# A change to a kernel

A Trainium2 kernel in Tile. Each change is traced through the code before it is run; then its result is given, and at the end why.

## The inputs

From the reference program:

~~~python
D_MODEL = 2048
BATCH = 1
SEQ = 256
DEPTH = 2
DEC_BATCH = 1
DEC_SEQ = 64
PAST_LEN = 512
CHUNK = 64
N_EVEN = (DEPTH + 1) // 2
N_ODD = DEPTH // 2
MLA_HEADS = 8
Q_RANK = 512
KV_RANK = 512
NOPE_DIM = 128
ROPE_DIM = 64
V_DIM = 128
ROPE_THETA = 10000.0
MLA_SCALE = (NOPE_DIM + ROPE_DIM) ** -0.5
MLA_QBLK = 128
MASK_NEG = -1e30
POOL_WINDOWS = (2, 4, 8, 16)
POOL_GROUPS = len(POOL_WINDOWS)
POOL_WIDTH = D_MODEL - MLA_HEADS * V_DIM
POOL_GROUP_DIM = POOL_WIDTH // POOL_GROUPS
POOL_KEEP = max(POOL_WINDOWS) - 1
IN_EVEN = Q_RANK + KV_RANK + ROPE_DIM + POOL_WIDTH
C_HEADS = 16
HEAD_F = 128
HEAD_I = D_MODEL // C_HEADS
C_FDIM = C_HEADS * HEAD_F
C_IDIM = C_HEADS * HEAD_I
IN_ODD = 2 * C_FDIM + 2 * C_IDIM
HGRN_BLK = 32
F_MIN = 1e-30
D_FF = 5632
CONV_W = 3
EPS = 1e-6
kernel_name = "mla_pool_hgrn2_convffn_stream_step"
F32 = jnp.float32
~~~

The reference program's inputs, by name, type and shape:

~~~text
x_prompt: float32 [1, 256, 2048]
x_sample: float32 [1, 64, 2048]
cache_mla_latent: float32 [1, 1, 512, 512]
cache_mla_krope: float32 [1, 1, 512, 64]
state_pool: float32 [1, 1, 15, 1024]
state_hgrn: float32 [1, 1, 16, 128, 128]
state_ffn_conv: float32 [2, 1, 2, 11264]
g_mix: float32 [2, 2048]
g_ffn: float32 [2, 2048]
g_final: float32 [2048]
w_in_a: float32 [1, 2048, 2112]
g_qa: float32 [1, 512]
w_qb: float32 [1, 512, 1536]
g_kva: float32 [1, 512]
w_uk: float32 [1, 512, 8, 128]
w_uv: float32 [1, 512, 8, 128]
w_pool: float32 [1, 4, 256, 256]
pool_scale: float32 [1, 1024]
w_out_a: float32 [1, 2048, 2048]
w_in_c: float32 [1, 2048, 8192]
lb_param: float32 [1, 2048]
g_onorm: float32 [1, 128]
w_out_c: float32 [1, 2048, 2048]
w_up: float32 [2, 2048, 11264]
conv_w: float32 [2, 3, 11264]
conv_b: float32 [2, 11264]
w_down: float32 [2, 5632, 2048]
~~~

## The kernel

This version passes the check below. Parts that the changes do not touch are left out, as marked.

~~~python
import numpy as np
import concourse.bacc as bacc
import concourse.bass as bass
import concourse.tile as tile
from concourse import mybir
from concourse.bass_utils import run_bass_kernel_spmd
F32 = mybir.dt.float32
F32R = mybir.dt.float32r
U8 = mybir.dt.uint8
AF = mybir.ActivationFunctionType
ALU = mybir.AluOpType
AX = mybir.AxisListType
P = 128
D = 2048
KD = D // P
LP, LS = 256, 64
T = LP + LS
PAST = 512
NKEY = T + PAST
DFF = 5632
MFF = DFF // P
QF = 11
NQ = MFF // QF
HEADS = 8
RD = 64
SCALE = (128 + RD) ** -0.5
CHEADS = 16
EPS = 1e-6
F_MIN = 1e-30
WINDOWS = (2, 4, 8, 16)
KEEP = 15
SUB = 8
CH = 8
RAW = 4
AHEAD = 3
NTILES = 6160
V_MIX, V_FFN, V_FIN, V_QA, V_KVA, V_PS, V_LB, V_ON, V_CNT, NV = 0, 32, 64, 80, 84, 88, 96, 112, 113, 129
LEVELS = (1, 2, 4, 8, 16, 32, 64)
class Trunk:
    def __init__(self, nc, tc, io):
        self.nc, self.tc, self.io = nc, tc, io
        self.order = []
        self.uid = 0
        self.pending = []
        self.bgs = []
        self.next_hi = self.next_lo = 0
    def name(self, s="t"):
        self.uid += 1
        return f"{s}{self.uid}"
    def psum(self):
        return self.ps.tile([P, 512], F32, tag="ps", name=self.name("ps"))
    def quad(self, dt=F32):
        return self.qp.tile([P, 4, T], dt, tag="q", name=self.name("q"))
    def tmp(self, tag, shape, dt=F32, bufs=2, pool=None):
        return (pool or self.tp).tile(shape, dt, tag=tag, bufs=bufs, name=self.name(tag))
    def load_chunk(self, c):
        if c * CH >= NTILES:
            return
        t = self.wp.tile([P, CH, P], F32, tag="raw", bufs=RAW, name=self.name("raw"))
        self.nc.sync.dma_start(t, self.io["w"][c].rearrange("p (t m) -> p t m", t=CH))
        self.raw[c] = t
    def split_hi(self, s):
        per = CH // SUB
        c, o = s // per, (s % per) * SUB
        hi = self.wp.tile([P, SUB, P], F32R, tag="whi", bufs=AHEAD + 1, name=self.name("whi"))
        self.nc.scalar.copy(hi, self.raw[c][:, o:o + SUB])
        self.whl[s] = [hi, None]
    def split_lo(self, s):
        per = CH // SUB
        c, o = s // per, (s % per) * SUB
        lo = self.wp.tile([P, SUB, P], F32R, tag="wlo", bufs=AHEAD + 1, name=self.name("wlo"))
        self.nc.vector.tensor_tensor(lo, self.raw[c][:, o:o + SUB], self.whl[s][0].bitcast(F32), op=ALU.subtract)
        self.whl[s][1] = lo
        if o + SUB == CH:
            del self.raw[c]
            self.load_chunk(c + RAW)
    def start_stream(self):
        self.raw, self.whl = {}, {}
        for c in range(RAW):
            self.load_chunk(c)
    def split_ahead(self, hi, lo):
        last = NTILES // SUB - 1
        while self.next_hi <= min(hi, last):
            self.split_hi(self.next_hi)
            self.next_hi += 1
        while self.next_lo <= min(lo, last):
            self.split_lo(self.next_lo)
            self.next_lo += 1
    def next_w(self, key, k, m):
        n = len(self.order)
        self.order.append((key, k, m))
        s, i = divmod(n, SUB)
        if i == 0:
            self.whl.pop(s - 1, None)
            self.split_ahead(s + AHEAD, s + AHEAD - 1)
        if i == 5:
            self.split_ahead(-1, s + AHEAD)
        hi, lo = self.whl[s]
        return hi[:, i], lo[:, i]
    def later(self, tiles, fn):
        self.pending.append([tiles, fn])
    def flush(self):
        while self.pending:
            todo, self.pending = self.pending, []
            for _, fn in todo:
                fn()
    def tick(self):
        for e in self.pending:
            e[0] -= 1
        due = [e for e in self.pending if e[0] <= 0]
        if due:
            self.pending = [e for e in self.pending if e[0] > 0]
            for e in due:
                e[1]()
        for e in list(self.bgs):
            e[1] -= 1
            if e[1] <= 0:
                self.step_bg(e)
    def add_bg(self, gen, delay):
        self.bgs.append([gen, delay])
    def step_bg(self, e):
        try:
            e[1] = next(e[0])
        except StopIteration:
            self.bgs.remove(e)
    def drain_bg(self):
        while self.bgs:
            self.step_bg(self.bgs[0])
    def mm(self, acc, key, k, m, xs, first, last):
        wh, wl = self.next_w(key, k, m)
        xh, xl = xs
        t = self.nc.tensor
        t.matmul(acc, wh, xh, start=first, stop=False)
        t.matmul(acc, wh, xl, start=False, stop=False)
        t.matmul(acc, wl, xh, start=False, stop=last)
        self.tick()
    def gemm(self, key, ms, ks, xs, evac, first=1, rest=1, tail=0, on_k=None, before=None):
        groups = [ms[:first]]
        i = first
        while i < len(ms):
            groups.append(ms[i:i + rest])
            i += rest
        for gi, g in enumerate(groups):
            accs = [self.psum()[:, :T] for _ in g]
            if gi == 0 and tail:
                steps = [(j, k) for j in range(len(g)) for k in ks[:-tail]]
                steps += [(j, k) for j in range(len(g)) for k in ks[-tail:]]
            else:
                steps = [(j, k) for k in ks for j in range(len(g))]
            for j, k in steps:
                if gi == 0 and on_k is not None and j == 0:
                    on_k(k)
                self.mm(accs[j], key, k, g[j], xs(k), k == ks[0], k == ks[-1])
            if gi == 0 and before is not None:
                before()
            for j, m in enumerate(g):
                evac(m, accs[j])
    def split_scaled(self, hi, lo, src, g, wait=0):
        self.nc.scalar.activation(hi, src, AF.Copy, scale=g)
        self.soon(wait, lambda: self.nc.vector.scalar_tensor_tensor(
            lo, src, g, hi.bitcast(F32), op0=ALU.mult, op1=ALU.subtract))
    def split_plain(self, hi, lo, src, wait=0):
        self.nc.scalar.copy(hi, src)
        self.soon(wait, lambda: self.nc.vector.tensor_tensor(lo, src, hi.bitcast(F32), op=ALU.subtract))
    def soon(self, wait, fn):
        if wait:
            self.later(wait, fn)
        else:
            fn()
    def new_ssq(self):
        return self.cp.tile([P, T], F32, tag="ssq", bufs=2, name=self.name("ssq"))
    def add_sq(self, ssq, src, first, wait=0):
        nc = self.nc
        if first:
            nc.scalar.activation(ssq, src, AF.Square)
        else:
            sq = self.cp.tile([P, T], F32, tag="sq", bufs=2, name=self.name("sq"))
            nc.scalar.activation(sq, src, AF.Square)
            self.soon(wait, lambda: nc.vector.tensor_add(ssq, ssq, sq))
    def std(self, ssq, n):
        p = self.psum()[:, :T]
        self.nc.tensor.matmul(p, self.ones, ssq, start=True, stop=True)
        std = self.cp.tile([P, T], F32, tag="std", bufs=1, name=self.name("std"))
        self.nc.scalar.activation(std, p, AF.Sqrt, bias=self.eps, scale=1.0 / n)
        return std
    def rstd(self, std, tag="rstd", bufs=2):
        r = self.cp.tile([P, T], F32, tag=tag, bufs=bufs, name=self.name(tag))
        self.nc.vector.reciprocal(r, std)
        return r
    def vec(self, i):
        return self.vecs[:, i:i + 1]
    def xt(self, k):
        return self.x[k // 4][:, k % 4]
    def begin_norm(self, gbase):
        self.xh = [self.quad(F32R) for _ in range(4)]
        self.xl = [self.quad(F32R) for _ in range(4)]
        self.ssq = self.new_ssq()
        self.gbase = gbase
    def prep(self, k, wait=2):
        src = self.xt(k)
        self.split_scaled(self.xh[k // 4][:, k % 4], self.xl[k // 4][:, k % 4], src, self.vec(self.gbase + k), wait)
        self.add_sq(self.ssq, src, k == 0, wait)
    def end_norm(self):
        std = self.std(self.ssq, D)
        def end():
            self.r = self.rstd(std)
        self.later(3, end)
    def spread(self, held, evac, start=4, step=4):
        self.later(start, self.end_norm)
        for i, (m, acc) in enumerate(held):
            self.later(start + 7 + step * i, lambda m=m, acc=acc: evac(m, acc))
    def xs(self, k):
        return self.xh[k // 4][:, k % 4], self.xl[k // 4][:, k % 4]
    def add_x(self, m, acc):
        self.nc.vector.tensor_add(self.xt(m), acc, self.xt(m))
    def run(self):
        nc, tc, io = self.nc, self.tc, self.io
        with (
            tc.tile_pool(name="cp", bufs=1) as self.cp,
            tc.tile_pool(name="wp", bufs=1) as self.wp,
            tc.tile_pool(name="qp", bufs=20) as self.qp,
            tc.tile_pool(name="ps", bufs=8, space=bass.MemoryType.PSUM) as self.ps,
        ):
            cp = self.cp
            self.vecs = cp.tile([P, NV], F32, name="vecs")
# ... lines 226 to 231 left out
            self.mats = cp.tile([P, 3, P], F32, name="mats")
            nc.gpsimd.dma_start(self.mats, io["mats"])
            self.ones, self.ident, self.perm = (self.mats[:, i] for i in range(3))
            self.eps = cp.tile([P, 1], F32, name="eps")
# ... lines 236 to 242 left out
    def layer0(self):
        nc, tc, io = self.nc, self.tc, self.io
        with tc.tile_pool(name="l0", bufs=1) as self.tp:
            tp = self.tp
            self.latT = tp.tile([P, 4, NKEY], F32, name="latT")
            self.kpe = tp.tile([P, NKEY], F32, name="kpe")
            self.latn = tp.tile([P, 7, 512], F32, name="latn")
            self.rope = tp.tile([P, 2, T], F32, name="rope")
# ... lines 251 to 256 left out
            with tc.tile_pool(name="l0a", bufs=1) as self.sp:
                ys = self.project()
                self.flush()
            with tc.tile_pool(name="l0b", bufs=1) as self.sp:
                self.attention(ys)
    def project(self):
        nc, io = self.nc, self.io
        poolst = self.sp.tile([P, 8, KEEP], F32, name="poolst")
        poolout = self.sp.tile([P, 8, 2, KEEP], F32, name="poolout")
# ... lines 266 to 271 left out
        def on_k(k):
            if k + 3 < KD:
                self.prep(k + 3)
        ckv = self.quad()
        st = {}
        def evac_kv(m, acc):
            if m == 0:
                st["ssq"] = self.new_ssq()
            nc.vector.tensor_tensor(ckv[:, m], acc, self.r, op=ALU.mult)
            self.add_sq(st["ssq"], ckv[:, m], m == 0, 2)
        pre = []
# ... lines 283 to 285 left out
        def evac_rope(m, acc):
            kr = self.tmp("kr", [P, T], bufs=1)
            nc.vector.tensor_tensor(kr, acc, self.r, op=ALU.mult)
            self.later(4, lambda: self.rotate(kr, [(self.kpe[:, :T], slice(0, P))]))
            self.later(8, lambda: nc.gpsimd.dma_start(io["o_kpe"], self.kpe[:RD, :T]))
        self.gemm("rope", [0], list(range(KD)), self.xs, evac_rope)
        def lat_std():
            st["std"] = self.std(st["ssq"], 512)
        def lat_norm():
            rkv = self.rstd(st["std"], tag="rkv", bufs=1)
            for m in range(4):
                nc.vector.scalar_tensor_tensor(
                    self.latT[:, m, :T], ckv[:, m], self.vec(V_KVA + m), rkv, op0=ALU.mult, op1=ALU.mult)
            nc.gpsimd.dma_start(io["o_lat"], self.latT[:, :, :T])
        def lat_tr(i, n):
            p = self.psum()
            for m in range(4):
                nc.tensor.transpose(p[:, m * P:(m + 1) * P], self.latT[:, m, i * P:(i + 1) * P], self.ident)
            nc.scalar.copy(self.latn[:n, i], p[:n])
# ... lines 305 to 309 left out
        sq = {}
        def evac_q(m, acc):
            if m == 0:
                sq["ssq"] = self.new_ssq()
                sq["h"], sq["l"] = self.quad(F32R), self.quad(F32R)
            nc.vector.tensor_tensor(cq[:, m], acc, self.r, op=ALU.mult)
            self.add_sq(sq["ssq"], cq[:, m], m == 0, 2)
            self.split_scaled(sq["h"][:, m], sq["l"][:, m], cq[:, m], self.vec(V_QA + m), 2)
        self.gemm("q", list(range(4)), list(range(KD)), self.xs, evac_q)
        def q_std():
            sq["std"] = self.std(sq["ssq"], 512)
        def q_norm():
            self.rq = self.rstd(sq["std"], tag="rq", bufs=1)
# ... lines 323 to 327 left out
        NE = KEEP + LP + KEEP + LS
# ... lines 329 to 356 left out
        def evac_p(m, acc):
            self.split_scaled(yh[m // 4][:, m % 4], yl[m // 4][:, m % 4], acc, self.vec(V_PS + m))
# ... lines 359 to 362 left out
        def ys(k):
            k -= 8
            return yh[k // 4][:, k % 4], yl[k // 4][:, k % 4]
# ... lines 366 to 374 left out
        for dst, rows in outs:
# ... lines 376 to 380 left out
    def attention(self, yp):
        nc, tc, io = self.nc, self.tc, self.io
        def pool_half(a, b, **kw):
            self.gemm("wo_a", list(range(a, b)), list(range(8, 16)), yp, self.add_x, **kw)
        pool_half(0, 6, first=2, tail=2)
# ... lines 386 to 393 left out
        tiles = [(u, i, min(P, n - i * P)) for u, n in ((4, 576), (0, 64), (1, 128), (2, 192), (3, 256))
                 for i in range(-(-n // P))]
        qn = self.qn
        def part_a(j):
            s = {}
            qt = self.quad(F32R).rearrange("p (a h) t -> p a h t", a=2)
            def evac_n(m, acc):
                q = self.tmp("qn", [P, T], pool=self.sp)
                nc.vector.tensor_tensor(q, acc, self.rq, op=ALU.mult)
                self.split_plain(qt[:, 0, m % 2], qt[:, 1, m % 2], q)
            def evac_r(m, acc):
                kr = self.tmp("kr", [P, T], bufs=1)
                nc.vector.tensor_tensor(kr, acc, self.rq, op=ALU.mult)
                b = bd[j % 2]
                self.later(5, lambda: self.rotate(
                    kr, [(b[0:64, :, 0:64], slice(0, 64)), (b[64:128, :, 64:128], slice(64, 128))]))
# ... lines 410 to 414 left out
            for hh in range(2):
                h = 2 * j + hh
                def evac_l(m, acc, hh=hh):
                    dst = ql[m // 2][:, m % 2, :, hh]
                    src = acc.rearrange("p (c q) -> p c q", q=64)
                    if m % 2:
                        nc.scalar.copy(dst, src)
                    else:
                        nc.vector.tensor_copy(dst, src)
# ... lines 424 to 429 left out
            def norm(u, v, o, n):
                if u == 4:
                    nc.vector.tensor_add(v[:, 4:5], v[:, 4:5], v[:, 5:6])
                nc.vector.reciprocal(v[:, 6:7], v[:, 4:5])
                nc.vector.tensor_scalar_mul(pq[:, o:o + n], pq[:, o:o + n], v[:, 6:7])
# ... lines 435 to 458 left out
        def part_d(j, pq):
            pt = self.tmp("pt", [P, len(tiles), P], bufs=1, pool=self.sp)
            for b in range(0, len(tiles), 4):
                g = tiles[b:b + 4]
                p = self.psum()
                for i, (u, kt, n) in enumerate(g):
                    o = off[u] + kt * P
                    nc.tensor.transpose(p[:, i * P:(i + 1) * P], pq[:, o:o + P], self.ident)
                nc.vector.tensor_copy(pt[:, b:b + len(g)], p[:, :len(g) * P].rearrange("p (i q) -> p i q", q=P))
            return pt
        def part_e(j, pt):
            oh = [self.quad(F32R) for _ in range(2)]
            ol = [self.quad(F32R) for _ in range(2)]
            finish = lambda: None
            for u in units:
                mine = [(i, kt, n) for i, (uu, kt, n) in enumerate(tiles) if uu == u]
                p = self.psum()
                for r in range(4):
                    for x, (i, kt, n) in enumerate(mine):
                        rows, lt = slice(0, n), (2 + kt if u == 4 else kt)
                        nc.tensor.matmul(p[:, r * P:(r + 1) * P], self.latn[rows, lt, r * P:(r + 1) * P],
                                         pt[rows, i], start=x == 0, stop=x == len(mine) - 1)
                pv = p.rearrange("p (r h q) -> p r h q", r=4, h=2)
                parts = [(t[:, :, u * 64:(u + 1) * 64] for t in (oh[hh], ol[hh])) for hh in range(2)]
                parts = [(hh, *x) for hh, x in enumerate(parts)]
                for hh, dh, dl in parts:
                    nc.scalar.copy(dh, pv[:, :, hh])
                finish()
                def finish(parts=parts, pv=pv):
                    for hh, dh, dl in parts:
                        nc.vector.tensor_tensor(dl, pv[:, :, hh], dh.bitcast(F32), op=ALU.subtract)
            finish()
            return oh, ol
        def part_f(j, o):
            for hh in range(2):
                h = 2 * j + hh
                def evac(m, acc, h=h):
                    self.split_plain(yh[h // 4][:, h % 4], yl[h // 4][:, h % 4], acc)
                self.gemm(f"uv{h}", [0], list(range(4)), lambda k, hh=hh: (o[0][hh][:, k], o[1][hh][:, k]), evac)
        ql = part_a(0)
        pool_half(6, 10)
        pq = part_b(0, ql)
        pool_half(10, 12)
        prev = None
        for j in range(4):
            ql = part_a(j + 1) if j < 3 else None
            pt = part_d(j, pq)
            if j == 0:
                pool_half(12, KD)
            if prev is not None:
                part_f(j - 1, prev)
            if j < 3:
                pq = part_b(j + 1, ql)
            prev = part_e(j, pt)
        ys = lambda k: (yh[k // 4][:, k % 4], yl[k // 4][:, k % 4])
        accs = [self.psum()[:, :T] for _ in range(4)]
        for k in range(6):
            for m in range(4):
                self.mm(accs[m], "wo_a", k, m, ys(k), k == 0, False)
        part_f(3, prev)
        self.begin_norm(V_FFN)
        def evac(m, acc):
            self.add_x(m, acc)
            self.prep(m)
        acc4 = self.psum()[:, :T]
        for k in range(6):
            self.mm(acc4, "wo_a", k, 4, ys(k), k == 0, False)
        for m in range(4):
            for k in (6, 7):
                self.mm(accs[m], "wo_a", k, m, ys(k), False, k == 7)
            evac(m, accs[m])
        for k in (6, 7):
            self.mm(acc4, "wo_a", k, 4, ys(k), False, k == 7)
        evac(4, acc4)
        self.gemm("wo_a", list(range(5, KD)), list(range(8)), ys, evac)
        self.flush()
    def ffn(self, l, next_g):
        nc, tc, io = self.nc, self.tc, self.io
        with tc.tile_pool(name=f"ffn{l}", bufs=1) as self.tp:
            cw = self.tp.tile([P, 2 * MFF, 6], F32, name=self.name("cw"))
            nc.gpsimd.dma_start(cw, io["conv"][l])
            cs = self.tp.tile([P, 2 * MFF, 2, 2], F32, name=self.name("cs"))
            NE = 4 + T
            held = {}
            def conv(m, acc):
                hx = self.tmp("hx", [P, NE], bufs=4)
                nc.gpsimd.memset(hx[:, 0:2], 0.0)
                nc.gpsimd.tensor_copy(hx[:, 2 + LP:4 + LP], cw[:, m, 4:6])
                nc.vector.tensor_tensor(hx[:, 2:2 + LP], acc[:, :LP], self.r[:, :LP], op=ALU.mult)
                nc.vector.tensor_tensor(hx[:, 4 + LP:], acc[:, LP:], self.r[:, LP:], op=ALU.mult)
                nc.gpsimd.tensor_copy(cs[:, m, 0], hx[:, LP:LP + 2])
                nc.gpsimd.tensor_copy(cs[:, m, 1], hx[:, NE - 2:])
                c = self.tmp("c", [P, NE - 2], bufs=4)
                nc.scalar.activation(c, hx[:, 2:], AF.Identity, bias=cw[:, m, 3:4], scale=cw[:, m, 2:3])
                return hx, c
            def taps(m, hx, c):
                nc.vector.scalar_tensor_tensor(c, hx[:, 1:NE - 1], cw[:, m, 1:2], c, op0=ALU.mult, op1=ALU.add)
                nc.vector.scalar_tensor_tensor(c, hx[:, :NE - 2], cw[:, m, 0:1], c, op0=ALU.mult, op1=ALU.add)
            def evac_up(m, acc):
                hx, c = conv(m, acc)
                def rest_a():
                    taps(m, hx, c)
                    s = self.tmp("sa", [P, NE - 2])
                    nc.scalar.activation(s, c, AF.Silu)
                    held[m] = s
                def rest_b(uh=uh, ul=ul):
                    taps(m, hx, c)
                    s = held.pop(m - MFF)
                    u = self.tmp("u", [P, T])
                    nc.vector.tensor_tensor(u[:, :LP], s[:, :LP], c[:, :LP], op=ALU.mult)
                    nc.vector.tensor_tensor(u[:, LP:], s[:, LP + 2:], c[:, LP + 2:], op=ALU.mult)
                    i = (m - MFF) % QF
                    self.split_plain(uh[i // 4][:, i % 4], ul[i // 4][:, i % 4], u, 2)
                self.later(2, rest_a if m < MFF else rest_b)
            for q in range(NQ):
                uh = [self.quad(F32R) for _ in range(3)]
                ul = [self.quad(F32R) for _ in range(3)]
                ms = [m for j in range(QF) for m in (q * QF + j, MFF + q * QF + j)]
                if q == 0:
                    pre = []
                    def hold(m, acc):
                        pre.append((m, acc))
                    self.gemm(f"up{l}", ms[:4], list(range(KD)), self.xs, hold, first=4)
                    self.spread(pre, evac_up)
                    self.gemm(f"up{l}", ms[4:], list(range(KD)), self.xs, evac_up)
                else:
                    self.gemm(f"up{l}", ms, list(range(KD)), self.xs, evac_up)
                last = q == NQ - 1
                if last:
                    nc.gpsimd.dma_start(io["o_conv"][l], cs)
                    if next_g is not None:
                        self.begin_norm(next_g)
                    else:
                        self.ssq = self.new_ssq()
                def evac_down(m, acc):
                    self.add_x(m, acc)
                    if last:
                        if next_g is not None:
                            self.prep(m)
                        else:
                            self.add_sq(self.ssq, self.xt(m), m == 0)
                us = lambda k, q=q: (uh[(k - q * QF) // 4][:, (k - q * QF) % 4],
                                     ul[(k - q * QF) // 4][:, (k - q * QF) % 4])
                self.gemm(f"down{l}", list(range(KD)), list(range(q * QF, (q + 1) * QF)), us, evac_down,
                          first=2, tail=1)
            self.flush()
    def layer1(self):
        nc, tc, io = self.nc, self.tc, self.io
        with tc.tile_pool(name="l1", bufs=1) as self.tp:
            tp = self.tp
            self.masks = tp.tile([P, 8, T], U8, name="masks")
            for i in range(8):
                t = self.tmp("ht", [P, T])
                nc.gpsimd.dma_start(t, io["masks"][i])
                nc.gpsimd.tensor_copy(self.masks[:, i], t)
            lbs = tp.tile([P, 4, CHEADS], F32, name="lbs")
            lb, oml = lbs[:, 0], lbs[:, 1]
            e, rs = lbs[:, 2], lbs[:, 3]
            src = self.vecs[:, V_LB:V_LB + CHEADS]
            nc.vector.tensor_sub(e, src, src)
            nc.scalar.activation(e, e, AF.Exp)
            nc.vector.reciprocal(rs, e)
            nc.vector.tensor_mul(rs, e, rs)
            nc.vector.tensor_sub(lb, rs, rs)
            nc.vector.tensor_scalar(lb, lb, 0.0, 1.0, op0=ALU.max, op1=ALU.min)
            nc.vector.tensor_scalar(oml, lb, -1.0, 1.0, op0=ALU.mult, op1=ALU.add)
            self.oh = [self.quad(F32R) for _ in range(4)]
            self.ol = [self.quad(F32R) for _ in range(4)]
            cur = {}
            def evac(i, acc):
                h, kind = divmod(i, 4)
                d = cur[h]
                t = self.tmp("hv" if kind == 1 else "ht", [P, T], bufs=2)
                nc.vector.tensor_tensor(t, acc, self.r, op=ALU.mult)
                if kind == 1:
                    d["v"] = t
                    return
                s = self.tmp("hs", [P, T], bufs=2)
                nc.scalar.activation(s, t, AF.Sigmoid)
                def rest_f():
                    nc.vector.tensor_scalar(t, s, oml[:, h:h + 1], lb[:, h:h + 1], op0=ALU.mult, op1=ALU.add)
                    d["f"] = self.tmp("hf", [P, T], bufs=2)
                    d["k"] = self.tmp("hk", [P, T], bufs=3)
                    nc.vector.tensor_scalar_max(d["f"], t, F_MIN)
                    nc.vector.tensor_scalar(d["k"], t, -1.0, 1.0, op0=ALU.mult, op1=ALU.add)
                def rest_qg():
                    n = "hq" if kind == 2 else "hg"
                    d[n] = self.tmp(n, [P, T], bufs=kind)
                    nc.vector.tensor_tensor(d[n], t, s, op=ALU.mult)
                self.later(4, rest_qg if kind else rest_f)
            ks = list(range(KD))
            for h in range(CHEADS):
                cur[h] = {}
                ms = [4 * h + i for i in range(4)]
                if h == 0:
                    pre = []
                    self.gemm("in_c", ms, ks, self.xs, lambda m, acc: pre.append((m, acc)), first=4)
                    self.spread(pre, evac)
                else:
                    self.gemm("in_c", ms, ks, self.xs, evac)
                self.add_bg(self.hgrn(h, cur[h]), 32 if h == 0 else 10)
            ys = lambda k: (self.oh[k // 4][:, k % 4], self.ol[k // 4][:, k % 4])
            self.gemm("wo_c", list(range(KD)), list(range(8)), ys, self.add_x)
            self.drain_bg()
            self.begin_norm(V_FFN + KD)
            def evac2(m, acc):
                self.add_x(m, acc)
                self.prep(m)
            self.gemm("wo_c", list(range(KD)), list(range(8, 16)), ys, evac2)
            self.flush()
    def hgrn(self, h, d):
        nc, io = self.nc, self.io
        q, k, f, v, g = d["hq"], d["k"], d["f"], d["v"], d["hg"]
        s0 = self.tmp("s0", [P, P], bufs=2)
        nc.gpsimd.dma_start(s0, io["s0"][h])
        WIN = ((0, 0, P), (P, P, P), (LP, LP - LS, LS))
        at = self.tmp("at", [P, T], bufs=2)
        nc.gpsimd.memset(at, 0.0)
        vt = self.tmp("vt", [P, 3, P], bufs=2)
        kt = self.tmp("kt", [P, 3, P], bufs=1)
        def turn(src, dst):
            p = self.psum()
            for i, (_, w, _) in enumerate(WIN):
                nc.tensor.transpose(p[:, i * P:(i + 1) * P], src[:, w:w + P], self.ident)
            nc.scalar.copy(dst, p[:, :3 * P].rearrange("p (i c) -> p i c", c=P))
        def level(kk, qq, n):
            p = self.psum()[:, :T]
            for c, w, m in WIN[:n]:
                nc.tensor.matmul(p[:, c:c + m], kk[:, w:w + P], qq[:, c:c + m], start=True, stop=True)
            return p
        def place(i, p, n):
            e = WIN[n - 1][0] + WIN[n - 1][2]
            nc.vector.copy_predicated(at[:, :e], self.masks[:, i, :e], p[:, :e])
        p = level(k, q, 3)
        q1 = self.tmp("hq1", [P, T], bufs=2)
        nc.vector.tensor_tensor(q1, q, f, op=ALU.mult)
        q = q1
        yield 2
        place(0, p, 3)
        turn(v, vt)
        yield 4
        tot = f
        for i, hb in enumerate(LEVELS):
            n = 2 if hb == 64 else 3
            e = LP if hb == 64 else T
            p = level(k, q, n)
            yield 2
            qv = q[:, :e].rearrange("p (b two h) -> p b two h", two=2, h=hb)
            kv = k[:, :e].rearrange("p (b two h) -> p b two h", two=2, h=hb)
            nb = e // (2 * hb)
            tv = tot[:, :2 * nb].rearrange("p (b two) -> p b two", two=2)
            nc.vector.tensor_tensor(qv[:, :, 1], qv[:, :, 1], tv[:, :, 0:1].to_broadcast([P, nb, hb]), op=ALU.mult)
            nc.vector.tensor_tensor(kv[:, :, 0], kv[:, :, 0], tv[:, :, 1:2].to_broadcast([P, nb, hb]), op=ALU.mult)
            nt = self.tmp(f"tot{hb}", [P, nb], bufs=2 if hb >= 32 else 1)
            nc.vector.tensor_tensor(nt, tv[:, :, 0], tv[:, :, 1], op=ALU.mult)
            place(i + 1, p, n)
            if hb == 32:
                tot_s = nt[:, 4:5]
            tot = nt
            yield 4
        turn(k, kt)
        yield 5
        st = self.psum()
        nc.tensor.matmul(st[:, 0:P], kt[:, 0], vt[:, 0], start=True, stop=True)
        nc.tensor.matmul(st[:, P:2 * P], kt[:, 1], vt[:, 1], start=True, stop=True)
        nc.tensor.matmul(st[:, 2 * P:3 * P], kt[LS:, 2], vt[LS:, 2], start=True, stop=True)
        s1 = self.tmp("s1", [P, P])
        so = self.tmp("so", [P, 2, P])
        nc.scalar.copy(s1, st[:, 0:P])
        yield 2
        nc.vector.scalar_tensor_tensor(so[:, 0], s1, tot[:, 1:2], st[:, P:2 * P], op0=ALU.mult, op1=ALU.add)
        nc.vector.scalar_tensor_tensor(so[:, 1], s0, tot_s, st[:, 2 * P:3 * P], op0=ALU.mult, op1=ALU.add)
        nc.gpsimd.dma_start(io["o_hgrn"][h], so)
        yield 3
        o = self.psum()[:, :T]
        nc.tensor.matmul(o[:, :P], vt[:, 0], at[:, :P], start=True, stop=True)
        nc.tensor.matmul(o[:, P:LP], vt[:, 1], at[:, P:LP], start=True, stop=False)
        nc.tensor.matmul(o[:, P:LP], s1, q[:, P:LP], start=False, stop=True)
        nc.tensor.matmul(o[:, LP:], vt[LS:, 2], at[LS:, LP:], start=True, stop=False)
        nc.tensor.matmul(o[:, LP:], s0, q[:, LP:], start=False, stop=True)
        sq = self.tmp("osq", [P, T], bufs=1)
        ob = self.tmp("ob", [P, T], bufs=1)
        nc.scalar.activation(sq, o, AF.Square)
        yield 2
        nc.vector.tensor_copy(ob, o)
        yield 3
        std = self.std(sq, P)
        yield 5
        r = self.rstd(std, tag="ro", bufs=1)
        nc.vector.tensor_tensor(ob, ob, r, op=ALU.mult)
        nc.vector.scalar_tensor_tensor(ob, ob, self.vec(V_ON), g, op0=ALU.mult, op1=ALU.mult)
        hi, lo = self.oh[h // 4][:, h % 4], self.ol[h // 4][:, h % 4]
        nc.scalar.copy(hi, ob)
        yield 3
        nc.vector.tensor_tensor(lo, ob, hi.bitcast(F32), op=ALU.subtract)
    def final(self):
        nc, io = self.nc, self.io
        r = self.rstd(self.std(self.ssq, D))
        for i in range(4):
            for j in range(4):
                nc.vector.scalar_tensor_tensor(
                    self.x[i][:, j], self.x[i][:, j], self.vec(V_FIN + 4 * i + j), r, op0=ALU.mult, op1=ALU.mult)
            nc.sync.dma_start(io["o_y"][i], self.x[i])
def constants():
    mats = np.zeros((P, 3, P), np.float32)
    mats[:, 0] = 1.0
    mats[:, 1] = np.eye(P, dtype=np.float32)
    for o in range(P):
        mats[o // 64 * 64 + (o % 64 + 32) % 64, 2, o] = 1.0
    inv = (10000.0 ** (-np.arange(0, RD, 2) / RD)).astype(np.float32)
    pos = np.concatenate([np.arange(LP), PAST + np.arange(LS)]).astype(np.float32)
    ang = (pos[:, None] * inv[None, :]).astype(np.float64)
    c, s = np.cos(ang).astype(np.float32).T, np.sin(ang).astype(np.float32).T
    rope = np.stack([np.concatenate([c, c, c, c]), np.concatenate([-s, s, -s, s])], axis=1)
    masks = np.zeros((8, P, T), np.float32)
    a = np.arange(P)
    block = np.zeros((8, P, P), bool)
    block[0] = np.eye(P, dtype=bool)
    for i, hb in enumerate(LEVELS):
        sb, tb = a[:, None] // hb, a[None, :] // hb
        block[i + 1] = (sb % 2 == 0) & (tb == sb + 1)
    for i in range(8):
        masks[i, :, :P] = masks[i, :, P:LP] = block[i]
        if i < 7:
            masks[i, LS:, LP:] = block[i][LS:, LS:]
    return mats, np.ascontiguousarray(rope), masks
def columns(v):
    return np.asarray(v, np.float32).reshape(-1, P).T
def kernel(x_prompt, x_sample, cache_mla_latent, cache_mla_krope, state_pool, state_hgrn, state_ffn_conv,
           g_mix, g_ffn, g_final, w_in_a, g_qa, w_qb, g_kva, w_uk, w_uv, w_pool, pool_scale, w_out_a,
           w_in_c, lb_param, g_onorm, w_out_c, w_up, conv_w, conv_b, w_down):
    A = np.asarray
    mats, rope, masks = constants()
    xT = np.concatenate([A(x_prompt)[0], A(x_sample)[0]]).T
    cl, ck = A(cache_mla_latent)[0, 0], A(cache_mla_krope)[0, 0]
    sp = A(state_pool)[0, 0]
    sc = A(state_ffn_conv)[:, 0]
    cw, cb = A(conv_w), A(conv_b)
    conv = np.concatenate([cw, cb[:, None], sc], axis=1)
    wi = A(w_in_a)[0]
    wq = A(w_qb)[0].reshape(512, HEADS, 128 + RD)
    mat = {
        "q": wi[:, :512], "kv": wi[:, 512:1024], "rope": np.concatenate([wi[:, 1024:1088]] * 2, axis=1),
        "z": wi[:, 1088:],
        "qb": np.concatenate([wq[:, :, :128].reshape(512, -1), wq[:, :, 128:].reshape(512, -1)], axis=1),
        "wo_a": A(w_out_a)[0], "in_c": None, "wo_c": A(w_out_c)[0],
    }
    wc = A(w_in_c)[0].reshape(D, 4, CHEADS, P)
    mat["in_c"] = wc[:, [1, 2, 0, 3]].transpose(0, 2, 1, 3).reshape(D, -1)
    for g in range(4):
        mat[f"pool{g}"] = A(w_pool)[0, g]
    for h in range(HEADS):
        mat[f"uk{h}"] = A(w_uk)[0, :, h].T
        mat[f"uv{h}"] = A(w_uv)[0, :, h]
    for l in range(2):
        mat[f"up{l}"], mat[f"down{l}"] = A(w_up)[l], A(w_down)[l]
    vecs = np.concatenate([
        columns(A(g_mix)), columns(A(g_ffn)), columns(g_final), columns(A(g_qa)[0]), columns(A(g_kva)[0]),
        columns(A(pool_scale)[0]), columns(A(lb_param)[0]), columns(A(g_onorm)[0]),
        np.broadcast_to((1.0 / np.arange(1, 17)).astype(np.float32), (P, 16)),
    ], axis=1)
    latn = np.zeros((640, 512), np.float32)
    latn[LS:LS + PAST] = cl
    ins = {
        "x": xT.reshape(4, 4, P, T).transpose(0, 2, 1, 3),
        "vecs": vecs, "mats": mats, "rope": rope, "masks": masks,
        "poolst": sp.T.reshape(8, P, KEEP).transpose(1, 0, 2),
        "latT": cl.T.reshape(4, P, PAST).transpose(1, 0, 2),
        "kpe": np.concatenate([ck.T, ck.T]),
        "latn": latn.reshape(5, P, 512).transpose(1, 0, 2),
        "conv": conv.reshape(2, 6, 2 * MFF, P).transpose(0, 3, 2, 1),
        "s0": A(state_hgrn)[0, 0],
    }
    outs = {
        "o_y": (4, P, 4, T), "o_lat": (P, 4, T), "o_kpe": (RD, T), "o_pool": (P, 8, 2, KEEP),
        "o_conv": (2, P, 2 * MFF, 2, 2), "o_hgrn": (CHEADS, P, 2, P),
    }
    nc = bacc.Bacc("TRN2", target_bir_lowering=False, num_devices=1)
    ins = {n: np.ascontiguousarray(a) for n, a in ins.items()}
    io = {n: nc.dram_tensor(n, a.shape, mybir.dt.from_np(a.dtype), kind="ExternalInput").ap() for n, a in ins.items()}
    io["w"] = nc.dram_tensor("w", (NTILES // CH, P, CH * P), F32, kind="ExternalInput").ap()
    for n, s in outs.items():
        io[n] = nc.dram_tensor(n, s, F32, kind="ExternalOutput").ap()
    with tile.TileContext(nc) as tc:
        with tc.manual_schedule():
            trunk = Trunk(nc, tc, io)
            trunk.run()
    w = np.empty((NTILES // CH, P, CH, P), np.float32)
    for n, (key, k, m) in enumerate(trunk.order):
        w[n // CH, :, n % CH] = mat[key][k * P:(k + 1) * P, m * P:(m + 1) * P]
    ins["w"] = w.reshape(NTILES // CH, P, CH * P)
    r = run_bass_kernel_spmd(nc, [ins], core_ids=[0]).results[0]
    y = r["o_y"].transpose(0, 2, 1, 3).reshape(D, T).T
    lat = r["o_lat"].transpose(1, 0, 2).reshape(512, T).T
    kpe = r["o_kpe"].T
    pool = r["o_pool"].transpose(2, 3, 1, 0).reshape(2, KEEP, 1024)
    cv = r["o_conv"].transpose(3, 0, 4, 2, 1).reshape(2, 2, 2, 2 * DFF)
    hg = r["o_hgrn"].transpose(2, 0, 1, 3)
    C = np.ascontiguousarray
    return (
        C(y[None, :LP]), C(y[None, LP:]),
        C(lat[None, None, :LP]), C(kpe[None, None, :LP]), C(pool[0][None, None]), C(hg[0][None, None]),
        C(cv[0][:, None]),
        C(lat[None, None, LP:]), C(kpe[None, None, LP:]), C(pool[1][None, None]), C(hg[1][None, None]),
        C(cv[1][:, None]),
    )
~~~

## The check

Each version is built for the chip and then run in the instruction-level simulator with its race detector on. The run must end, and the outputs must be finite and agree with the reference within bounds. A version can fail by a data race, a semaphore race, a deadlock, NaN or inf, wrong values, a read of memory that it has not written, or a refusal by the build. The simulator fills memory that was never written with NaN and refuses most reads of bytes that still belong to an earlier tile. Tile gives a tile its slot at its first write; tiles of one tag take their slots in the order in which the code first writes them, while other ready work may be reordered; a deadlock over slots is found when the kernel is built. The race detector takes semaphore waits and drains, with what follows from them, as order. Queue order serves between TensorE's matmuls and transposes, except in the row-tile case below; on another engine it does not order a compute instruction's write after an earlier compute instruction's read, whatever the distance. It also counts as data races, when nothing orders them, two engines on one PSUM bank and 32-partition quadrant, reads included; two matmuls from different row tiles of one tiling mode into one bank and quadrant; and two Pool instructions in which different Q7 cores both read or both write the same 16 partitions, the cores being counted from each operand's start partition. A wait on an engine's compute instruction covers its earlier compute instructions. Most reads of SBUF or PSUM bytes last written under another tensor's name are refused, padding included.

## Change 1, to the kernel above

~~~diff
--- before.py
+++ after.py
@@ -606,11 +606,14 @@
         nc, tc, io = self.nc, self.tc, self.io
         with tc.tile_pool(name="l1", bufs=1) as self.tp:
             tp = self.tp
-            self.masks = tp.tile([P, 8, T], U8, name="masks")
-            for i in range(8):
-                t = self.tmp("ht", [P, T])
-                nc.gpsimd.dma_start(t, io["masks"][i])
-                nc.gpsimd.tensor_copy(self.masks[:, i], t)
+            self.masks = tp.tile([P, 8, P], U8, name="masks")
+            t = self.tmp("hs", [P, 8, P], bufs=1)
+            nc.gpsimd.dma_start(t, io["masks"])
+            nc.gpsimd.tensor_copy(self.masks, t)
+            self.qz = tp.tile([P, 2, P], F32, name="qz")
+            nc.gpsimd.memset(self.qz, 0.0)
+            self.vz = tp.tile([P, 2, P], F32, name="vz")
+            nc.gpsimd.memset(self.vz, 0.0)
             lbs = tp.tile([P, 4, CHEADS], F32, name="lbs")
             lb, oml = lbs[:, 0], lbs[:, 1]
             e, rs = lbs[:, 2], lbs[:, 3]
@@ -626,37 +629,44 @@
             self.ol = [self.quad(F32R) for _ in range(4)]
             cur = {}
             def evac(i, acc):
-                h, kind = divmod(i, 4)
-                d = cur[h]
-                t = self.tmp("hv" if kind == 1 else "ht", [P, T], bufs=2)
-                nc.vector.tensor_tensor(t, acc, self.r, op=ALU.mult)
-                if kind == 1:
-                    d["v"] = t
+                pr, kind, hh = i // 8, i % 8 // 2, i % 2
+                d = cur[pr]
+                n = ("hf", "hq", "hv", "hg")[kind]
+                if not hh:
+                    d[n] = self.tmp(n, [P, 2 * T], bufs=2 if kind < 2 else 1)
+                t = d[n]
+                if not hh:
+                    nc.vector.tensor_tensor(t[:, :T], acc, self.r, op=ALU.mult)
                     return
-                s = self.tmp("hs", [P, T], bufs=2)
+                nc.vector.tensor_tensor(t[:, T + LS:], acc[:, :LP], self.r[:, :LP], op=ALU.mult)
+                nc.vector.tensor_tensor(t[:, T:T + LS], acc[:, LP:], self.r[:, LP:], op=ALU.mult)
+                if kind == 2:
+                    return
+                s = self.tmp("hs", [P, 2 * T], bufs=1)
                 nc.scalar.activation(s, t, AF.Sigmoid)
                 def rest_f():
-                    nc.vector.tensor_scalar(t, s, oml[:, h:h + 1], lb[:, h:h + 1], op0=ALU.mult, op1=ALU.add)
-                    d["f"] = self.tmp("hf", [P, T], bufs=2)
-                    d["k"] = self.tmp("hk", [P, T], bufs=3)
-                    nc.vector.tensor_scalar_max(d["f"], t, F_MIN)
-                    nc.vector.tensor_scalar(d["k"], t, -1.0, 1.0, op0=ALU.mult, op1=ALU.add)
+                    k = d["hk"] = self.tmp("hk", [P, 2 * T], bufs=2)
+                    for j in range(2):
+                        h, c = 2 * pr + j, slice(j * T, (j + 1) * T)
+                        nc.vector.tensor_scalar(s[:, c], s[:, c], oml[:, h:h + 1], lb[:, h:h + 1],
+                                                op0=ALU.mult, op1=ALU.add)
+                    nc.vector.tensor_scalar_max(t, s, F_MIN)
+                    nc.vector.tensor_scalar(k, s, -1.0, 1.0, op0=ALU.mult, op1=ALU.add)
                 def rest_qg():
-                    n = "hq" if kind == 2 else "hg"
-                    d[n] = self.tmp(n, [P, T], bufs=kind)
-                    nc.vector.tensor_tensor(d[n], t, s, op=ALU.mult)
-                self.later(4, rest_qg if kind else rest_f)
+                    nc.vector.tensor_tensor(t, t, s, op=ALU.mult)
+                self.later(5, rest_qg if kind else rest_f)
             ks = list(range(KD))
-            for h in range(CHEADS):
-                cur[h] = {}
-                ms = [4 * h + i for i in range(4)]
-                if h == 0:
+            for pr in range(CHEADS // 2):
+                cur[pr] = {}
+                ms = [8 * pr + i for i in range(8)]
+                if pr == 0:
                     pre = []
-                    self.gemm("in_c", ms, ks, self.xs, lambda m, acc: pre.append((m, acc)), first=4)
+                    self.gemm("in_c", ms[:4], ks, self.xs, lambda m, acc: pre.append((m, acc)), first=4)
                     self.spread(pre, evac)
                 else:
-                    self.gemm("in_c", ms, ks, self.xs, evac)
-                self.add_bg(self.hgrn(h, cur[h]), 32 if h == 0 else 10)
+                    self.gemm("in_c", ms[:4], ks, self.xs, evac)
+                self.add_bg(self.hgrn(pr, cur[pr]), 32 if pr == 0 else 11)
+                self.gemm("in_c", ms[4:], ks, self.xs, evac)
             ys = lambda k: (self.oh[k // 4][:, k % 4], self.ol[k // 4][:, k % 4])
             self.gemm("wo_c", list(range(KD)), list(range(8)), ys, self.add_x)
             self.drain_bg()
@@ -666,91 +676,121 @@
                 self.prep(m)
             self.gemm("wo_c", list(range(KD)), list(range(8, 16)), ys, evac2)
             self.flush()
-    def hgrn(self, h, d):
+    def hgrn(self, pr, d):
         nc, io = self.nc, self.io
-        q, k, f, v, g = d["hq"], d["k"], d["f"], d["v"], d["hg"]
-        s0 = self.tmp("s0", [P, P], bufs=2)
-        nc.gpsimd.dma_start(s0, io["s0"][h])
-        WIN = ((0, 0, P), (P, P, P), (LP, LP - LS, LS))
-        at = self.tmp("at", [P, T], bufs=2)
+        NW = 5
+        q, k, f = d["hq"], d["hk"], d["hf"]
+        s0 = self.tmp("s0", [P, 2, P], bufs=1)
+        nc.gpsimd.dma_start(s0, io["s0"][2 * pr:2 * pr + 2].rearrange("h d v -> d h v"))
+        at = self.tmp("at", [P, NW, P], bufs=1)
         nc.gpsimd.memset(at, 0.0)
-        vt = self.tmp("vt", [P, 3, P], bufs=2)
-        kt = self.tmp("kt", [P, 3, P], bufs=1)
-        def turn(src, dst):
-            p = self.psum()
-            for i, (_, w, _) in enumerate(WIN):
-                nc.tensor.transpose(p[:, i * P:(i + 1) * P], src[:, w:w + P], self.ident)
-            nc.scalar.copy(dst, p[:, :3 * P].rearrange("p (i c) -> p i c", c=P))
-        def level(kk, qq, n):
-            p = self.psum()[:, :T]
-            for c, w, m in WIN[:n]:
-                nc.tensor.matmul(p[:, c:c + m], kk[:, w:w + P], qq[:, c:c + m], start=True, stop=True)
-            return p
-        def place(i, p, n):
-            e = WIN[n - 1][0] + WIN[n - 1][2]
-            nc.vector.copy_predicated(at[:, :e], self.masks[:, i, :e], p[:, :e])
-        p = level(k, q, 3)
-        q1 = self.tmp("hq1", [P, T], bufs=2)
-        nc.vector.tensor_tensor(q1, q, f, op=ALU.mult)
-        q = q1
+        def win(t, w):
+            return t[:, w * P:(w + 1) * P]
+        def five(fn):
+            a, b = self.psum(), self.psum()
+            for w in range(NW):
+                fn(a[:, w * P:(w + 1) * P] if w < 4 else b[:, :P], w)
+            return a.rearrange("p (w c) -> p w c", c=P), b[:, :P].rearrange("p (w c) -> p w c", c=P)
+        def level(skip=None):
+            def one(o, w):
+                if w != skip:
+                    nc.tensor.matmul(o, win(k, w), win(q, w), start=True, stop=True)
+            return five(one)
+        def place(i, p, skip=None):
+            spans = ((0, 4, 0), (4, 5, 1)) if skip is None else ((0, 2, 0), (3, 4, 0), (4, 5, 1))
+            for a, b, j in spans:
+                src = p[j][:, a:b] if j == 0 else p[j]
+                nc.vector.copy_predicated(at[:, a:b], self.masks[:, i:i + 1].to_broadcast([P, b - a, P]), src)
+        def turn(src, name):
+            dst = self.tmp(name, [P, NW, P], bufs=1)
+            a, b = five(lambda o, w: nc.tensor.transpose(o, win(src, w), self.ident))
+            nc.scalar.copy(dst[:, :4], a)
+            nc.scalar.copy(dst[:, 4:], b)
+            return dst
+        p = level()
         yield 2
-        place(0, p, 3)
-        turn(v, vt)
+        nc.vector.tensor_tensor(q, q, f, op=ALU.mult)
+        place(0, p)
         yield 4
         tot = f
         for i, hb in enumerate(LEVELS):
-            n = 2 if hb == 64 else 3
-            e = LP if hb == 64 else T
-            p = level(k, q, n)
+            p = level(2 if hb == 64 else None)
             yield 2
-            qv = q[:, :e].rearrange("p (b two h) -> p b two h", two=2, h=hb)
-            kv = k[:, :e].rearrange("p (b two h) -> p b two h", two=2, h=hb)
-            nb = e // (2 * hb)
-            tv = tot[:, :2 * nb].rearrange("p (b two) -> p b two", two=2)
-            nc.vector.tensor_tensor(qv[:, :, 1], qv[:, :, 1], tv[:, :, 0:1].to_broadcast([P, nb, hb]), op=ALU.mult)
-            nc.vector.tensor_tensor(kv[:, :, 0], kv[:, :, 0], tv[:, :, 1:2].to_broadcast([P, nb, hb]), op=ALU.mult)
-            nt = self.tmp(f"tot{hb}", [P, nb], bufs=2 if hb >= 32 else 1)
+            nb = 2 * T // (2 * hb)
+            qv, kv = (t.rearrange("p (b two h) -> p b two h", two=2, h=hb) for t in (q, k))
+            tv = tot.rearrange("p (b two) -> p b two", two=2)
+            for a, b in ((0, 2), (3, 5)) if hb == 64 else ((0, nb),):
+                qs, kl = qv[:, a:b, 1], kv[:, a:b, 0]
+                nc.vector.tensor_tensor(qs, qs, tv[:, a:b, 0:1].to_broadcast([P, b - a, hb]), op=ALU.mult)
+                nc.vector.tensor_tensor(kl, kl, tv[:, a:b, 1:2].to_broadcast([P, b - a, hb]), op=ALU.mult)
+            nt = self.tmp(f"tot{hb}", [P, nb], bufs=1)
             nc.vector.tensor_tensor(nt, tv[:, :, 0], tv[:, :, 1], op=ALU.mult)
-            place(i + 1, p, n)
+            place(i + 1, p, 2 if hb == 64 else None)
             if hb == 32:
-                tot_s = nt[:, 4:5]
+                ts = nt
             tot = nt
             yield 4
-        turn(k, kt)
+        kt = turn(k, "kt")
+        nc.gpsimd.tensor_copy(self.qz[:, 0, :LS], q[:, LP:T])
+        nc.gpsimd.tensor_copy(self.qz[:, 1, LS:], q[:, T:T + LS])
+        yield 2
+        vt = turn(d["hv"], "vt")
+        yield 2
+        nc.gpsimd.tensor_copy(self.vz[:LS, 0], vt[:LS, 2])
+        nc.gpsimd.tensor_copy(self.vz[LS:, 1], vt[LS:, 2])
+        yield 4
+        sa, sb = self.psum(), self.psum()
+        for j in range(2):
+            for i in range(2):
+                w = 3 * j + i
+                nc.tensor.matmul(sa[:, (2 * i + j) * P:(2 * i + j + 1) * P], kt[:, w], vt[:, w], start=True, stop=True)
+        nc.tensor.matmul(sb[:, :2 * P], kt[:, 2], self.vz.rearrange("p j v -> p (j v)"), start=True, stop=True)
+        s1 = self.tmp("s1", [P, 2, P], bufs=1)
+        so = self.tmp("so", [P, 2, 2, P], bufs=1)
+        nc.scalar.copy(s1, sa[:, :2 * P].rearrange("p (j v) -> p j v", v=P))
+        yield 2
+        for j in range(2):
+            nc.vector.scalar_tensor_tensor(so[:, j, 0], s1[:, j], tot[:, 3 * j + 1:3 * j + 2],
+                                           sa[:, (2 + j) * P:(3 + j) * P], op0=ALU.mult, op1=ALU.add)
+            nc.vector.scalar_tensor_tensor(so[:, j, 1], s0[:, j], ts[:, 4 + j:5 + j],
+                                           sb[:, j * P:(j + 1) * P], op0=ALU.mult, op1=ALU.add)
+        nc.gpsimd.dma_start(io["o_hgrn"][2 * pr:2 * pr + 2].rearrange("h d a v -> d h a v"), so)
+        yield 3
+        def out(o, w):
+            nc.tensor.matmul(o, at[:, w], vt[:, w], start=True, stop=w in (0, 3))
+            if w in (1, 4):
+                nc.tensor.matmul(o, win(q, w), s1[:, w // 3], start=False, stop=True)
+            if w == 2:
+                for j in range(2):
+                    nc.tensor.matmul(o, self.qz[:, j], s0[:, j], start=False, stop=j == 1)
+        oa, ob = five(out)
+        on = self.tmp("on", [P, NW, P], bufs=1)
+        nc.scalar.activation(on[:, :4], oa, AF.Square)
+        nc.scalar.activation(on[:, 4:], ob, AF.Square)
+        yield 4
+        st = self.tmp("ost", [P, 3, 8], bufs=1)
+        nc.vector.reduce_sum(st[:, 0, :NW], on, axis=AX.X)
+        nc.scalar.activation(st[:, 1, :NW], st[:, 0, :NW], AF.Sqrt, bias=self.eps, scale=1.0 / P)
         yield 5
-        st = self.psum()
-        nc.tensor.matmul(st[:, 0:P], kt[:, 0], vt[:, 0], start=True, stop=True)
-        nc.tensor.matmul(st[:, P:2 * P], kt[:, 1], vt[:, 1], start=True, stop=True)
-        nc.tensor.matmul(st[:, 2 * P:3 * P], kt[LS:, 2], vt[LS:, 2], start=True, stop=True)
-        s1 = self.tmp("s1", [P, P])
-        so = self.tmp("so", [P, 2, P])
-        nc.scalar.copy(s1, st[:, 0:P])
+        nc.vector.reciprocal(st[:, 2, :NW], st[:, 1, :NW])
+        for o, a, b in ((oa, 0, 4), (ob, 4, 5)):
+            nc.vector.tensor_tensor(on[:, a:b], o, st[:, 2, a:b].unsqueeze(2).to_broadcast([P, b - a, P]), op=ALU.mult)
+        yield 5
+        ya, yb = five(lambda o, w: nc.tensor.transpose(o, on[:, w], self.ident))
         yield 2
-        nc.vector.scalar_tensor_tensor(so[:, 0], s1, tot[:, 1:2], st[:, P:2 * P], op0=ALU.mult, op1=ALU.add)
-        nc.vector.scalar_tensor_tensor(so[:, 1], s0, tot_s, st[:, 2 * P:3 * P], op0=ALU.mult, op1=ALU.add)
-        nc.gpsimd.dma_start(io["o_hgrn"][h], so)
+        g = d["hg"].rearrange("p (w c) -> p w c", c=P)
+        for y, a, b in ((ya, 0, 4), (yb, 4, 5)):
+            nc.vector.scalar_tensor_tensor(g[:, a:b], y, self.vec(V_ON), g[:, a:b], op0=ALU.mult, op1=ALU.mult)
+        g = d["hg"]
+        parts = []
+        for j, (c, o, n) in enumerate(((0, 0, T), (T + LS, 0, LP), (T, LP, LS))):
+            h = 2 * pr + (j > 0)
+            parts.append((self.oh[h // 4][:, h % 4, o:o + n], self.ol[h // 4][:, h % 4, o:o + n], g[:, c:c + n]))
+        for hi, lo, src in parts:
+            nc.scalar.copy(hi, src)
         yield 3
-        o = self.psum()[:, :T]
-        nc.tensor.matmul(o[:, :P], vt[:, 0], at[:, :P], start=True, stop=True)
-        nc.tensor.matmul(o[:, P:LP], vt[:, 1], at[:, P:LP], start=True, stop=False)
-        nc.tensor.matmul(o[:, P:LP], s1, q[:, P:LP], start=False, stop=True)
-        nc.tensor.matmul(o[:, LP:], vt[LS:, 2], at[LS:, LP:], start=True, stop=False)
-        nc.tensor.matmul(o[:, LP:], s0, q[:, LP:], start=False, stop=True)
-        sq = self.tmp("osq", [P, T], bufs=1)
-        ob = self.tmp("ob", [P, T], bufs=1)
-        nc.scalar.activation(sq, o, AF.Square)
-        yield 2
-        nc.vector.tensor_copy(ob, o)
-        yield 3
-        std = self.std(sq, P)
-        yield 5
-        r = self.rstd(std, tag="ro", bufs=1)
-        nc.vector.tensor_tensor(ob, ob, r, op=ALU.mult)
-        nc.vector.scalar_tensor_tensor(ob, ob, self.vec(V_ON), g, op0=ALU.mult, op1=ALU.mult)
-        hi, lo = self.oh[h // 4][:, h % 4], self.ol[h // 4][:, h % 4]
-        nc.scalar.copy(hi, ob)
-        yield 3
-        nc.vector.tensor_tensor(lo, ob, hi.bitcast(F32), op=ALU.subtract)
+        for hi, lo, src in parts:
+            nc.vector.tensor_tensor(lo, src, hi.bitcast(F32), op=ALU.subtract)
     def final(self):
         nc, io = self.nc, self.io
         r = self.rstd(self.std(self.ssq, D))
@@ -770,17 +810,12 @@
     ang = (pos[:, None] * inv[None, :]).astype(np.float64)
     c, s = np.cos(ang).astype(np.float32).T, np.sin(ang).astype(np.float32).T
     rope = np.stack([np.concatenate([c, c, c, c]), np.concatenate([-s, s, -s, s])], axis=1)
-    masks = np.zeros((8, P, T), np.float32)
     a = np.arange(P)
-    block = np.zeros((8, P, P), bool)
-    block[0] = np.eye(P, dtype=bool)
+    masks = np.zeros((P, 8, P), np.float32)
+    masks[:, 0] = np.eye(P)
     for i, hb in enumerate(LEVELS):
         sb, tb = a[:, None] // hb, a[None, :] // hb
-        block[i + 1] = (sb % 2 == 0) & (tb == sb + 1)
-    for i in range(8):
-        masks[i, :, :P] = masks[i, :, P:LP] = block[i]
-        if i < 7:
-            masks[i, LS:, LP:] = block[i][LS:, LS:]
+        masks[:, i + 1] = (sb % 2 == 0) & (tb == sb + 1)
     return mats, np.ascontiguousarray(rope), masks
 def columns(v):
     return np.asarray(v, np.float32).reshape(-1, P).T
@@ -804,7 +839,7 @@
         "wo_a": A(w_out_a)[0], "in_c": None, "wo_c": A(w_out_c)[0],
     }
     wc = A(w_in_c)[0].reshape(D, 4, CHEADS, P)
-    mat["in_c"] = wc[:, [1, 2, 0, 3]].transpose(0, 2, 1, 3).reshape(D, -1)
+    mat["in_c"] = wc[:, [1, 0, 2, 3]].reshape(D, 4, 8, 2, P).transpose(0, 2, 1, 3, 4).reshape(D, -1)
     for g in range(4):
         mat[f"pool{g}"] = A(w_pool)[0, g]
     for h in range(HEADS):
~~~

### Trace

1. The hunks in order.
 - Masks: `self.masks` goes from [P,8,T] to [P,8,P]. One staging tile under tag `hs` (bufs=1) is loaded. New `qz` and `vz` [P,2,P] are zeroed by Pool.
 - `evac`: heads are handled in pairs. Tags `hf`, `hq`, `hv`, `hg`, `hk` and `hs` become [P,2T], and tag `ht` goes.
 - Loop: eight pairs, each with two gemms of four columns and one background generator.
 - `hgrn`: five windows of 128. Every stage takes two PSUM tiles. New tags are `on` and `ost`; tags `hq1`, `osq`, `ob` and `ro` go.
 - `constants`: masks become (P,8,P).
 - `in_c`: its columns are reordered.

2. Column order. `[1, 0, 2, 3]` followed by the reshape gives pair, kind, half. `i // 8, i % 8 // 2, i % 2` reads the same order, so kinds 0..3 are f, q, v, g. The old order `[1, 2, 0, 3]` had v as kind 1 and q as kind 2, which agrees. Closed.

3. Layout. Head A fills 0..319. Head B puts its samples at 320..383 and its prompt at 384..639. The windows are therefore A0, A1, (A sample, B sample), B0, B1. The `parts` triples (0,0,320), (384,0,256), (320,256,64) undo that order.

4. Recurrence, by hand.
 - hb=1: nb=320, and `tot` is f with 640 columns.
 - hb=8: nb=40.
 - hb=64: nb=5, with ranges (0,2) and (3,5), so window 2 is skipped.
 - The hb=32 `nt` has ten entries. Columns 256..319 are entry 4 and 320..383 entry 5, which is `ts[:, 4 + j]`. `tot[:, 3*j+1]` takes entries 1 and 4, the second prompt windows.
 - Could A attend to B in window 2? Mask levels up to 32 stay inside 64 columns, level 64 is skipped, and `at` was memset to zero.
 - `qz` and `vz` keep the other head's half at zero, so the carried states do not mix either.

5. Ticks after `add_bg`, for a middle pair.
 - m=3 evacuates at 0 and `rest_qg` for q runs at 5; the generator starts at 11.
 - The yields before `turn(k, "kt")` sum to 6 + 7·6 = 48, so that happens at 59 and `hv` is read at 61. `hv` was completed by m=5 at 32.
 - `hg` is finished at 64 + 5 = 69 and first read at 88. The last step is at 91, before the next generator at 128 + 11.
 - Pair 0: the held evacuations run at 11, 15, 19, 23, with `rest_f` at 20, q's rest at 28 and the generator at 32.
 - `hs` with one slot: f's last use is at 20 and q's first write at 23. Later uses are at least 32 ticks apart.
 - Pair 7 ends 27 ticks into the first `wo_c` gemm, which reads only heads 0..7.
 No accessor of an old tile is emitted after its successor's first write, so no slot cycle appears.

6. PSUM slots. A generator holds at most two tiles, since each pair is read before the next is taken. Add one gemm accumulator. The worst startup is four held, one gemm and one `std`, six of eight.

7. PSUM flags and unread parts. In `out`, window 1 starts and then accumulates before window 2's start clears the bank's bits, so no open group is cut. The Trainium skill's PSUM page says a start clears the whole bank's bits and not its data. At level 64 window 2 of the bank is unwritten, and `((0, 2, 0), (3, 4, 0), (4, 5, 1))` does not read it. `sa` is read by ACT and then DVE; DVE needs `s1`, so they are ordered.

8. Space.
 - `wp` is 3·16384 = 49152 and `qp` 102400. The printed `cp` tiles are 544+1536+32+2560+2560+1280+2560+1280+1280 = 13632.
 - `l1`: 1024+4096+2048+256 = 7424; hf, hq, hk 15360; hv, hg 5120; s0 1024; at, kt, vt 7680; tots 2592; s1 1024; so 2048; on 2560; ost 96. Sum 44928.
 - Total 210112 against about 208 KiB. It fits by about 2,700 on printed lines; `run` is partly left out, so a hidden tile could eat into this.

9. Output stage. `on` holds squares by token, `reduce_sum` gives [P,5], and `ost` is read only where written. The transposes return [v,t], so `vec(V_ON)` is per partition again. Each DVE instruction takes one PSUM input. The DMA views `h d v -> d h v` and `h d a v -> d h a v` match `s0` and `so`.

10. Pool instructions. The order per pair is the `at` memset, two `qz` copies over 128 partitions, then `self.vz[:LS, 0], vt[:LS, 2]` and `self.vz[LS:, 1], vt[LS:, 2]`. The last one starts at partition 64. Counted from the operand's start, cores 0..3 serve 64..127. In the full-width copies cores 4..7 serve them.

11. Is the last copy ordered after the early memsets of `vz`? DVE's `place` waits for Pool's `at` memset, which comes later on Pool. PE's `kt` transposes wait for DVE's later writes of `k`, ACT copies `vt` after PE, and the copy waits for ACT. That chain closes it. The next pair's `at` memset waits for PE's `out` matmuls, which follow the matmul reading `vz`, so that side closes too.

12. Is it ordered after this pair's `qz` copies? They are issued after the `kt` turn. The copy's waits lead to ACT's `vt` copy, to PE's transposes of `hv`, and to old PSUM and `vt` users. None of these reads `qz`; its first reader is window 2 in `out`, later. `hq` has two slots, and its next write is some 50 ticks off, so no DVE wait on the `qz` copies falls between. No data dependence puts a wait on them before the `vz` copies.

13. By the check's wording, core 4 in the `qz` copy and core 0 in the last `vz` copy both read partitions 64..79 and both write them, with nothing between. The GPSIMD page of the Trainium skill says consecutive Pool instructions are no barrier between Q7 cores. The tensors differ, so there is no data dependence for Tile to turn into a wait. Whether Tile adds a guard for this pattern is not shown.

14. Weighing. Arithmetic, slots, PSUM and printed space close. The open fault is the likely unordered Pool pair in the first `hgrn`, which the stated detector rule covers literally. The remaining doubts are a Tile guard for it and the thin space margin. The forecast is a data race between a `qz` copy and `self.vz[LS:, 1], vt[LS:, 2]`.

Verdict before the run: it fails with a data race (chance of passing: 42 in 100).

### Result

The version passed the check.

## Why change 1 passed

A near version failed with a data race:

~~~text
PsumBankConflict: PSUM bank conflict (core 0): PE WRITE(ps1999_14254) and the earlier PE WRITE(ps1999_14254) both use PSUM bank 0, partitions 0-31, and nothing orders them: the earlier instruction is PE instruction #9171 and engine PE is only synchronized with PE instructions through #9153. PSUM collision: two Tensor Engine matmuls from different row tiles (stationary operands at SBUF partitions 0 and 64, tiling mode 64x128) write the same PSUM bank quadrant (partitions 0-127 and 0-127) without ordering. The PE array runs different row tiles of one tiling mode concurrently; on trn2 this is NRT error 1004 (PSUM_COLLISION) at 4 or more fp32 columns per matmul and silently wrong sums at 1-2 col [cut]
~~~

From that version to this one:

~~~diff
--- before.py
+++ after.py
@@ -613,4 +613,6 @@
             self.qz = tp.tile([P, 2, P], F32, name="qz")
             nc.gpsimd.memset(self.qz, 0.0)
+            self.vz = tp.tile([P, 2, P], F32, name="vz")
+            nc.gpsimd.memset(self.vz, 0.0)
             lbs = tp.tile([P, 4, CHEADS], F32, name="lbs")
             lb, oml = lbs[:, 0], lbs[:, 1]
@@ -734,5 +736,8 @@
         yield 2
         vt = turn(d["hv"], "vt")
-        yield 5
+        yield 2
+        nc.gpsimd.tensor_copy(self.vz[:LS, 0], vt[:LS, 2])
+        nc.gpsimd.tensor_copy(self.vz[LS:, 1], vt[LS:, 2])
+        yield 4
         sa, sb = self.psum(), self.psum()
         for j in range(2):
@@ -740,6 +745,5 @@
                 w = 3 * j + i
                 nc.tensor.matmul(sa[:, (2 * i + j) * P:(2 * i + j + 1) * P], kt[:, w], vt[:, w], start=True, stop=True)
-            r = slice(j * LS, (j + 1) * LS)
-            nc.tensor.matmul(sb[:, j * P:(j + 1) * P], kt[r, 2], vt[r, 2], start=True, stop=True)
+        nc.tensor.matmul(sb[:, :2 * P], kt[:, 2], self.vz.rearrange("p j v -> p (j v)"), start=True, stop=True)
         s1 = self.tmp("s1", [P, 2, P], bufs=1)
         so = self.tmp("so", [P, 2, 2, P], bufs=1)
~~~

The change could most easily have broken in the state sums of the mixed window, where head A's samples sit on partitions 0-63 and head B's on 64-127. The near version multiplied the halves separately: `r = slice(j * LS, (j + 1) * LS)` with `kt[r, 2], vt[r, 2]`, both into `sb`. Its message reports stationary operands at SBUF partitions 0 and 64, tiling mode 64x128, writing one bank with nothing ordering them; the message names instructions and not source, but those two products are the only matmuls that the repair replaces, and the repair passed.

The deciding rule is in the message and in the PSUM page of the Trainium skill: different row tiles of one tiling mode may not write one bank and quadrant at the same time, and queue order does not keep them apart.

The passing version issues one full-height product, `kt[:, 2], self.vz.rearrange("p j v -> p (j v)")`. `vz` holds A's rows in columns 0-127 and B's in columns 128-255, with zeros elsewhere, so 128 rows contract without mixing heads. The early memset of `vz` puts those zeros there, and the half copies never write over them. `qz` is padded along its token columns instead, so that each head's carried state reaches only its own half of window 2 in `out`.

In `hgrn` the original kernel's half-height products, `kt[LS:, 2]` into `st` and `vt[LS:, 2]` into `o`, all start at partition 64, so no two of them are different row tiles of one tiling mode, which is what the rule names; that kernel passed the check.

On a chip. No chip run of this version is shown, and a pass in the simulator leaves that open.

The trace in hindsight. Step 14's forecast of a data race went wrong; it rested on steps 12 and 13. Step 13 claimed that core 4 in the `qz` copy and core 0 in `self.vz[LS:, 1], vt[LS:, 2]` meet on partitions 64..79 "with nothing between", and step 14 called the rule literally covered. The two touch different tensors: one reads `q` and writes `self.qz`, the other reads `vt` and writes `self.vz`. Step 13 noticed that, and it read the check's rule as printed: the rule names the same 16 partitions, reads included, and not shared bytes. So either a wait that step 12 did not find orders the pair, or the detector asks for more than the printed rule; the pass does not say which.

Step 7 examined the bank bits and the reads of `sa`, but never asked which row tiles write `sb`. The full-height `kt[:, 2]` with `self.vz` is the place that mattered. Step 4 mentioned `vz` only for head mixing. Step 11's ordering of the memsets stands.

To carry over. When two heads are packed into one 128-partition window, check whether matmuls with half-height operands at partitions 0 and 64 write one PSUM bank; a zero-padded full-height operand removes the second row tile.
